# A change to a kernel

A Trainium2 kernel in Tile. Each change is traced through the code before it is run; then its result is given, and at the end why.

## The inputs

From the reference program:

~~~python
D_MODEL = 2048
BATCH = 1
SEQ = 256
DEPTH = 2
DEC_BATCH = 1
DEC_SEQ = 64
PAST_LEN = 512
CHUNK = 64
N_EVEN = (DEPTH + 1) // 2
N_ODD = DEPTH // 2
MLA_HEADS = 8
Q_RANK = 512
KV_RANK = 512
NOPE_DIM = 128
ROPE_DIM = 64
V_DIM = 128
ROPE_THETA = 10000.0
MLA_SCALE = (NOPE_DIM + ROPE_DIM) ** -0.5
MLA_QBLK = 128
MASK_NEG = -1e30
POOL_WINDOWS = (2, 4, 8, 16)
POOL_GROUPS = len(POOL_WINDOWS)
POOL_WIDTH = D_MODEL - MLA_HEADS * V_DIM
POOL_GROUP_DIM = POOL_WIDTH // POOL_GROUPS
POOL_KEEP = max(POOL_WINDOWS) - 1
IN_EVEN = Q_RANK + KV_RANK + ROPE_DIM + POOL_WIDTH
C_HEADS = 16
HEAD_F = 128
HEAD_I = D_MODEL // C_HEADS
C_FDIM = C_HEADS * HEAD_F
C_IDIM = C_HEADS * HEAD_I
IN_ODD = 2 * C_FDIM + 2 * C_IDIM
HGRN_BLK = 32
F_MIN = 1e-30
D_FF = 5632
CONV_W = 3
EPS = 1e-6
kernel_name = "mla_pool_hgrn2_convffn_stream_step"
F32 = jnp.float32
~~~

The reference program's inputs, by name, type and shape:

~~~text
x_prompt: float32 [1, 256, 2048]
x_sample: float32 [1, 64, 2048]
cache_mla_latent: float32 [1, 1, 512, 512]
cache_mla_krope: float32 [1, 1, 512, 64]
state_pool: float32 [1, 1, 15, 1024]
state_hgrn: float32 [1, 1, 16, 128, 128]
state_ffn_conv: float32 [2, 1, 2, 11264]
g_mix: float32 [2, 2048]
g_ffn: float32 [2, 2048]
g_final: float32 [2048]
w_in_a: float32 [1, 2048, 2112]
g_qa: float32 [1, 512]
w_qb: float32 [1, 512, 1536]
g_kva: float32 [1, 512]
w_uk: float32 [1, 512, 8, 128]
w_uv: float32 [1, 512, 8, 128]
w_pool: float32 [1, 4, 256, 256]
pool_scale: float32 [1, 1024]
w_out_a: float32 [1, 2048, 2048]
w_in_c: float32 [1, 2048, 8192]
lb_param: float32 [1, 2048]
g_onorm: float32 [1, 128]
w_out_c: float32 [1, 2048, 2048]
w_up: float32 [2, 2048, 11264]
conv_w: float32 [2, 3, 11264]
conv_b: float32 [2, 11264]
w_down: float32 [2, 5632, 2048]
~~~

## The kernel

This version passes the check below. Parts that the changes do not touch are left out, as marked.

~~~python
import numpy as np
import concourse.bacc as bacc
import concourse.bass as bass
import concourse.tile as tile
from concourse import mybir
from concourse.bass_utils import run_bass_kernel_spmd
F32 = mybir.dt.float32
F32R = mybir.dt.float32r
U8 = mybir.dt.uint8
AF = mybir.ActivationFunctionType
ALU = mybir.AluOpType
AX = mybir.AxisListType
P = 128
D = 2048
KD = D // P
LP, LS = 256, 64
T = LP + LS
PAST = 512
NKEY = T + PAST
DFF = 5632
MFF = DFF // P
QF = 11
NQ = MFF // QF
HEADS = 8
RD = 64
SCALE = (128 + RD) ** -0.5
CHEADS = 16
EPS = 1e-6
F_MIN = 1e-30
WINDOWS = (2, 4, 8, 16)
KEEP = 15
SUB = 8
CH = 8
RAW = 4
AHEAD = 3
NTILES = 6160
V_MIX, V_FFN, V_FIN, V_QA, V_KVA, V_PS, V_LB, V_ON, V_CNT, NV = 0, 32, 64, 80, 84, 88, 96, 112, 113, 129
LEVELS = (1, 2, 4, 8, 16, 32, 64)
class Trunk:
    def __init__(self, nc, tc, io):
        self.nc, self.tc, self.io = nc, tc, io
        self.order = []
        self.uid = 0
        self.pending = []
        self.bgs = []
        self.next_hi = self.next_lo = 0
    def name(self, s="t"):
        self.uid += 1
        return f"{s}{self.uid}"
    def psum(self):
        return self.ps.tile([P, 512], F32, tag="ps", name=self.name("ps"))
    def quad(self, dt=F32):
        return self.qp.tile([P, 4, T], dt, tag="q", name=self.name("q"))
    def tmp(self, tag, shape, dt=F32, bufs=2, pool=None):
        return (pool or self.tp).tile(shape, dt, tag=tag, bufs=bufs, name=self.name(tag))
    def load_chunk(self, c):
        if c * CH >= NTILES:
            return
        t = self.wp.tile([P, CH, P], F32, tag="raw", bufs=RAW, name=self.name("raw"))
        self.nc.sync.dma_start(t, self.io["w"][c].rearrange("p (t m) -> p t m", t=CH))
        self.raw[c] = t
    def split_hi(self, s):
        per = CH // SUB
        c, o = s // per, (s % per) * SUB
        hi = self.wp.tile([P, SUB, P], F32R, tag="whi", bufs=AHEAD + 1, name=self.name("whi"))
        self.nc.scalar.copy(hi, self.raw[c][:, o:o + SUB])
        self.whl[s] = [hi, None]
    def split_lo(self, s):
        per = CH // SUB
        c, o = s // per, (s % per) * SUB
        lo = self.wp.tile([P, SUB, P], F32R, tag="wlo", bufs=AHEAD + 1, name=self.name("wlo"))
        self.nc.vector.tensor_tensor(lo, self.raw[c][:, o:o + SUB], self.whl[s][0].bitcast(F32), op=ALU.subtract)
        self.whl[s][1] = lo
        if o + SUB == CH:
            del self.raw[c]
            self.load_chunk(c + RAW)
    def start_stream(self):
        self.raw, self.whl = {}, {}
        for c in range(RAW):
            self.load_chunk(c)
    def split_ahead(self, hi, lo):
        last = NTILES // SUB - 1
        while self.next_hi <= min(hi, last):
            self.split_hi(self.next_hi)
            self.next_hi += 1
        while self.next_lo <= min(lo, last):
            self.split_lo(self.next_lo)
            self.next_lo += 1
    def next_w(self, key, k, m):
        n = len(self.order)
        self.order.append((key, k, m))
        s, i = divmod(n, SUB)
        if i == 0:
            self.whl.pop(s - 1, None)
            self.split_ahead(s + AHEAD, s + AHEAD - 1)
        if i == 5:
            self.split_ahead(-1, s + AHEAD)
        hi, lo = self.whl[s]
        self.wpos = hi, lo, i
        return hi[:, i], lo[:, i]
    def next_w2(self, key, k, m):
        self.next_w(key, k, m)
        self.next_w(key, k, m + 1)
        hi, lo, i = self.wpos
        assert i % 2 == 1
        return tuple(t[:, i - 1:i + 1].rearrange("p a m -> p (a m)") for t in (hi, lo))
    def later(self, tiles, fn):
        self.pending.append([tiles, fn])
    def flush(self):
        while self.pending:
            todo, self.pending = self.pending, []
            for _, fn in todo:
                fn()
    def tick(self):
        for e in self.pending:
            e[0] -= 1
        due = [e for e in self.pending if e[0] <= 0]
        if due:
            self.pending = [e for e in self.pending if e[0] > 0]
            for e in due:
                e[1]()
        for e in list(self.bgs):
            e[1] -= 1
            if e[1] <= 0:
                self.step_bg(e)
    def add_bg(self, gen, delay):
        self.bgs.append([gen, delay])
    def step_bg(self, e):
        try:
            e[1] = next(e[0])
        except StopIteration:
            self.bgs.remove(e)
    def drain_bg(self):
        while self.bgs:
            self.step_bg(self.bgs[0])
    def mm(self, acc, key, k, m, xs, first, last):
        wh, wl = self.next_w(key, k, m)
        xh, xl = xs
        t = self.nc.tensor
        t.matmul(acc, wh, xh, start=first, stop=False)
        t.matmul(acc, wh, xl, start=False, stop=False)
        t.matmul(acc, wl, xh, start=False, stop=last)
        self.tick()
    def gemm(self, key, ms, ks, xs, evac, first=1, rest=1, tail=0, on_k=None, before=None):
        groups = [ms[:first]]
        i = first
        while i < len(ms):
            groups.append(ms[i:i + rest])
            i += rest
        for gi, g in enumerate(groups):
            accs = [self.psum()[:, :T] for _ in g]
            if gi == 0 and tail:
                steps = [(j, k) for j in range(len(g)) for k in ks[:-tail]]
                steps += [(j, k) for j in range(len(g)) for k in ks[-tail:]]
            else:
                steps = [(j, k) for k in ks for j in range(len(g))]
            for j, k in steps:
                if gi == 0 and on_k is not None and j == 0:
                    on_k(k)
                self.mm(accs[j], key, k, g[j], xs(k), k == ks[0], k == ks[-1])
            if gi == 0 and before is not None:
                before()
            for j, m in enumerate(g):
                evac(m, accs[j])
    def split_scaled(self, hi, lo, src, g, wait=0):
        self.nc.scalar.activation(hi, src, AF.Copy, scale=g)
        self.soon(wait, lambda: self.nc.vector.scalar_tensor_tensor(
            lo, src, g, hi.bitcast(F32), op0=ALU.mult, op1=ALU.subtract))
    def split_plain(self, hi, lo, src, wait=0):
        self.nc.scalar.copy(hi, src)
        self.soon(wait, lambda: self.nc.vector.tensor_tensor(lo, src, hi.bitcast(F32), op=ALU.subtract))
    def soon(self, wait, fn):
        if wait:
            self.later(wait, fn)
        else:
            fn()
    def new_ssq(self):
        return self.cp.tile([P, T], F32, tag="ssq", bufs=2, name=self.name("ssq"))
    def add_sq(self, ssq, src, first, wait=0):
        nc = self.nc
        if first:
            nc.scalar.activation(ssq, src, AF.Square)
        else:
            sq = self.cp.tile([P, T], F32, tag="sq", bufs=2, name=self.name("sq"))
            nc.scalar.activation(sq, src, AF.Square)
            self.soon(wait, lambda: nc.vector.tensor_add(ssq, ssq, sq))
    def std(self, ssq, n):
        p = self.psum()[:, :T]
        self.nc.tensor.matmul(p, self.ones, ssq, start=True, stop=True)
        std = self.cp.tile([P, T], F32, tag="std", bufs=1, name=self.name("std"))
        self.nc.scalar.activation(std, p, AF.Sqrt, bias=self.eps, scale=1.0 / n)
        return std
    def rstd(self, std, tag="rstd", bufs=2):
        r = self.cp.tile([P, T], F32, tag=tag, bufs=bufs, name=self.name(tag))
        self.nc.vector.reciprocal(r, std)
        return r
    def vec(self, i):
        return self.vecs[:, i:i + 1]
    def xt(self, k):
        return self.x[k // 4][:, k % 4]
    def begin_norm(self, gbase):
        self.xh = [self.quad(F32R) for _ in range(4)]
        self.xl = [self.quad(F32R) for _ in range(4)]
        self.ssq = self.new_ssq()
        self.gbase = gbase
    def prep(self, k, wait=2):
        src = self.xt(k)
        self.split_scaled(self.xh[k // 4][:, k % 4], self.xl[k // 4][:, k % 4], src, self.vec(self.gbase + k), wait)
        self.add_sq(self.ssq, src, k == 0, wait)
    def end_norm(self):
        std = self.std(self.ssq, D)
        def end():
            self.r = self.rstd(std)
        self.later(3, end)
    def spread(self, held, evac, start=4, step=4):
        self.later(start, self.end_norm)
        for i, (m, acc) in enumerate(held):
            self.later(start + 7 + step * i, lambda m=m, acc=acc: evac(m, acc))
    def xs(self, k):
        return self.xh[k // 4][:, k % 4], self.xl[k // 4][:, k % 4]
    def add_x(self, m, acc):
        self.nc.vector.tensor_add(self.xt(m), acc, self.xt(m))
    def run(self):
        nc, tc, io = self.nc, self.tc, self.io
        with (
            tc.tile_pool(name="cp", bufs=1) as self.cp,
            tc.tile_pool(name="wp", bufs=1) as self.wp,
            tc.tile_pool(name="qp", bufs=20) as self.qp,
            tc.tile_pool(name="ps", bufs=8, space=bass.MemoryType.PSUM) as self.ps,
        ):
            cp = self.cp
            self.vecs = cp.tile([P, NV], F32, name="vecs")
            nc.scalar.dma_start(self.vecs, io["vecs"])
            self.x = [self.quad() for _ in range(4)]
            nc.scalar.dma_start(self.x[0], io["x"][0])
            self.start_stream()
            for i in range(1, 4):
                nc.scalar.dma_start(self.x[i], io["x"][i])
            self.mats = cp.tile([P, 3, P], F32, name="mats")
            nc.gpsimd.dma_start(self.mats, io["mats"])
            self.ones, self.ident, self.perm = (self.mats[:, i] for i in range(3))
            self.eps = cp.tile([P, 1], F32, name="eps")
            nc.gpsimd.memset(self.eps, EPS)
            self.layer0()
            self.ffn(0, V_MIX + KD)
            self.layer1()
            self.ffn(1, None)
            self.final()
        assert len(self.order) == NTILES, len(self.order)
    def layer0(self):
        nc, tc, io = self.nc, self.tc, self.io
        with tc.tile_pool(name="l0", bufs=1) as self.tp:
            tp = self.tp
            self.latT = tp.tile([P, 4, NKEY], F32, name="latT")
            self.kpe = tp.tile([P, NKEY], F32, name="kpe")
            self.latn = tp.tile([P, 7, 512], F32, name="latn")
            self.rope = tp.tile([P, 2, T], F32, name="rope")
            for dst, src in (
                (self.rope, io["rope"]), (self.latT[:, :, T:], io["latT"]),
                (self.kpe[:, T:], io["kpe"]),
                (self.latn[LS:, 2], io["latn"][LS:, 0]), (self.latn[:, 3:], io["latn"][:, 1:]),
            ):
                nc.gpsimd.dma_start(dst, src)
            with tc.tile_pool(name="l0a", bufs=1) as self.sp:
                ys = self.project()
                self.flush()
            with tc.tile_pool(name="l0b", bufs=1) as self.sp:
                self.attention(ys)
    def project(self):
        nc, io = self.nc, self.io
        poolst = self.sp.tile([P, 8, KEEP], F32, name="poolst")
        poolout = self.sp.tile([P, 8, 2, KEEP], F32, name="poolout")
        nc.gpsimd.dma_start(poolst, io["poolst"])
        self.split_ahead(0, 0)
        self.begin_norm(V_MIX)
        for k in range(3):
            self.prep(k, 0)
        self.split_ahead(1, 1)
        def on_k(k):
            if k + 3 < KD:
                self.prep(k + 3)
        ckv = self.quad()
        st = {}
        def evac_kv(m, acc):
            if m == 0:
                st["ssq"] = self.new_ssq()
            nc.vector.tensor_tensor(ckv[:, m], acc, self.r, op=ALU.mult)
            self.add_sq(st["ssq"], ckv[:, m], m == 0, 2)
        pre = []
        self.gemm("kv", list(range(4)), list(range(KD)), self.xs, lambda m, acc: pre.append((m, acc)), first=4,
                  on_k=on_k)
        self.spread(pre, evac_kv)
        def evac_rope(m, acc):
            kr = self.tmp("kr", [P, T], bufs=1)
            nc.vector.tensor_tensor(kr, acc, self.r, op=ALU.mult)
            self.later(4, lambda: self.rotate(kr, [(self.kpe[:, :T], slice(0, P))]))
            self.later(8, lambda: nc.gpsimd.dma_start(io["o_kpe"], self.kpe[:RD, :T]))
        self.gemm("rope", [0], list(range(KD)), self.xs, evac_rope)
        def lat_std():
            st["std"] = self.std(st["ssq"], 512)
        def lat_norm():
            rkv = self.rstd(st["std"], tag="rkv", bufs=1)
            for m in range(4):
                nc.vector.scalar_tensor_tensor(
                    self.latT[:, m, :T], ckv[:, m], self.vec(V_KVA + m), rkv, op0=ALU.mult, op1=ALU.mult)
            nc.gpsimd.dma_start(io["o_lat"], self.latT[:, :, :T])
            self.lath, self.latl = self.quad(F32R), self.quad(F32R)
            nc.scalar.copy(self.lath[:, :, :LP], self.latT[:, :, :LP])
            self.later(4, lambda: nc.vector.tensor_tensor(
                self.latl[:, :, :LP], self.latT[:, :, :LP], self.lath[:, :, :LP].bitcast(F32), op=ALU.subtract))
        def lat_tr(i, n):
            p = self.psum()
            for m in range(4):
                nc.tensor.transpose(p[:, m * P:(m + 1) * P], self.latT[:, m, i * P:(i + 1) * P], self.ident)
            nc.scalar.copy(self.latn[:n, i], p[:n])
        self.later(16, lat_std)
        self.later(20, lat_norm)
        for i, n in enumerate((P, P, LS)):
            self.later(40 + 4 * i, lambda i=i, n=n: lat_tr(i, n))
        cq = self.quad()
        sq = {}
        def evac_q(m, acc):
            if m == 0:
                sq["ssq"] = self.new_ssq()
                sq["h"], sq["l"] = self.quad(F32R), self.quad(F32R)
            nc.vector.tensor_tensor(cq[:, m], acc, self.r, op=ALU.mult)
            self.add_sq(sq["ssq"], cq[:, m], m == 0, 2)
            self.split_scaled(sq["h"][:, m], sq["l"][:, m], cq[:, m], self.vec(V_QA + m), 2)
        self.gemm("q", list(range(4)), list(range(KD)), self.xs, evac_q)
        def q_std():
            sq["std"] = self.std(sq["ssq"], 512)
        def q_norm():
            self.rq = self.rstd(sq["std"], tag="rq", bufs=1)
        self.later(8, q_std)
        self.later(11, q_norm)
        self.qn = (sq["h"], sq["l"])
        ph = [self.quad(F32R) for _ in range(2)]
        pl = [self.quad(F32R) for _ in range(2)]
        NE = KEEP + LP + KEEP + LS
        def evac_z(m, acc):
            g = m // 2
            w = WINDOWS[g]
            z = self.tmp("z", [P, NE], pool=self.sp)
            nc.gpsimd.memset(z[:, :KEEP], 0.0)
            nc.gpsimd.tensor_copy(z[:, KEEP + LP:2 * KEEP + LP], poolst[:, m])
            nc.vector.tensor_tensor(z[:, KEEP:KEEP + LP], acc[:, :LP], self.r[:, :LP], op=ALU.mult)
            nc.vector.tensor_tensor(z[:, 2 * KEEP + LP:], acc[:, LP:], self.r[:, LP:], op=ALU.mult)
            nc.gpsimd.tensor_copy(poolout[:, m, 0], z[:, LP:LP + KEEP])
            nc.gpsimd.tensor_copy(poolout[:, m, 1], z[:, NE - KEEP:])
            s, h, lo = z, 1, 0
            while h < w:
                n = self.tmp("zs", [P, NE], pool=self.sp)
                nc.vector.tensor_add(n[:, lo + h:], s[:, lo + h:], s[:, lo:NE - h])
                s, lo, h = n, lo + h, 2 * h
            p = self.tmp("p", [P, T], bufs=1, pool=self.sp)
            for a, b, o in ((KEEP, LP, 0), (2 * KEEP + LP, LS, LP)):
                nc.vector.scalar_tensor_tensor(
                    p[:, o:o + b], s[:, a:a + b], 1.0 / w, z[:, a:a + b], op0=ALU.mult, op1=ALU.subtract)
            e = w - 1
            nc.vector.tensor_tensor(p[:, :e], s[:, KEEP:KEEP + e], self.vecs[:, V_CNT:V_CNT + e], op=ALU.mult)
            nc.vector.tensor_tensor(p[:, :e], p[:, :e], z[:, KEEP:KEEP + e], op=ALU.subtract)
            self.split_plain(ph[m // 4][:, m % 4], pl[m // 4][:, m % 4], p, 2)
            if m == 7:
                nc.gpsimd.dma_start(io["o_pool"], poolout)
        self.gemm("z", list(range(8)), list(range(KD)), self.xs, evac_z)
        yh = [self.quad(F32R) for _ in range(2)]
        yl = [self.quad(F32R) for _ in range(2)]
        def evac_p(m, acc):
            self.split_scaled(yh[m // 4][:, m % 4], yl[m // 4][:, m % 4], acc, self.vec(V_PS + m))
        for g in range(4):
            self.gemm(f"pool{g}", [0, 1], [0, 1],
                      lambda k, g=g: (ph[g // 2][:, (2 * g + k) % 4], pl[g // 2][:, (2 * g + k) % 4]),
                      lambda m, acc, g=g: evac_p(2 * g + m, acc))
        def ys(k):
            k -= 8
            return yh[k // 4][:, k % 4], yl[k // 4][:, k % 4]
# ... lines 377 to 385 left out
        for dst, rows in outs:
# ... lines 387 to 391 left out
    def attention(self, yp):
        nc, tc, io = self.nc, self.tc, self.io
        def pool_half(a, b, **kw):
            self.gemm("wo_a", list(range(a, b)), list(range(8, 16)), yp, self.add_x, **kw)
        pool_half(0, 6, first=2, tail=2)
# ... lines 397 to 405 left out
        pt = self.sp.tile([P, 11, P], F32, name="pt")
# ... lines 407 to 411 left out
            def evac_n(m, acc):
                q = self.tmp("qn", [P, T], pool=self.sp)
                nc.vector.tensor_tensor(q, acc, self.rq, op=ALU.mult)
                self.split_plain(qt[:, 0, m % 2], qt[:, 1, m % 2], q)
            def evac_r(m, acc):
                kr = self.tmp("kr", [P, T], bufs=1)
                nc.vector.tensor_tensor(kr, acc, self.rq, op=ALU.mult)
                b = bd[j % 2]
                self.later(5, lambda: self.rotate(
                    kr, [(b[0:64, :, 0:64], slice(0, 64)), (b[64:128, :, 64:128], slice(64, 128))]))
# ... lines 422 to 428 left out
                def evac_l(m, acc, hh=hh):
                    dst = ql[m // 2][:, m % 2, :, hh]
                    src = acc.rearrange("p (c q) -> p c q", q=64)
                    if m % 2:
                        nc.scalar.copy(dst, src)
                    else:
                        nc.vector.tensor_copy(dst, src)
# ... lines 436 to 441 left out
            def norm(u, v, o, n):
                if u == 4:
                    nc.vector.tensor_add(v[:, 4:5], v[:, 4:5], v[:, 5:6])
                nc.vector.reciprocal(v[:, 6:7], v[:, 4:5])
                nc.vector.tensor_scalar_mul(pq[:, o:o + n], pq[:, o:o + n], v[:, 6:7])
# ... lines 447 to 486 left out
        def part_e():
            oq = self.quad(F32R).rearrange("p a t -> p (a t)")[:, :1024].rearrange("p (s c) -> p s c", s=2)
            p = self.psum()
            for r in range(4):
                for kt in range(5):
                    nc.tensor.matmul(p[:, r * P:(r + 1) * P], self.latn[:, 2 + kt, r * P:(r + 1) * P],
                                     pt[:, kt if kt < 4 else 10], start=kt == 0, stop=kt == 4)
            self.split_plain(oq[:, 0], oq[:, 1], p)
            return oq.rearrange("p s (r c) -> p s r c", r=4)
# ... lines 496 to 498 left out
            def three(acc, xh, xl, w, r):
                nc.tensor.matmul(acc, xh, w[0], start=r == 0, stop=False)
                nc.tensor.matmul(acc, xl, w[0], start=False, stop=False)
                nc.tensor.matmul(acc, xh, w[1], start=False, stop=r == 3)
# ... lines 503 to 519 left out
        def part_g(j, v):
            t = self.psum()[:, :P]
            nc.tensor.transpose(t, v[:, 512:640], self.ident)
            for hh in range(2):
# ... lines 524 to 528 left out
                nc.tensor.matmul(y[:, P:], vh[1], ph[:, 8:10, hh], start=False, stop=True)
                hi, lo = yh[h // 4][:, h % 4], yl[h // 4][:, h % 4]
                self.split_plain(hi[:, LP:], lo[:, LP:], t[:, hh * LS:(hh + 1) * LS])
                self.split_plain(hi[:, :LP], lo[:, :LP], y)
        ql = part_a(0)
        pool_half(6, 10)
        pq = part_b(0, ql)
        pool_half(10, 12)
        for j in range(4):
            ql = part_a(j + 1) if j < 3 else None
            if j:
                part_g(j - 1, v)
            part_d(pq)
            if j == 0:
                pool_half(12, KD)
            if j < 3:
                pq = part_b(j + 1, ql)
            oq = part_e()
            v = part_f(j, oq)
        ys = lambda k: (yh[k // 4][:, k % 4], yl[k // 4][:, k % 4])
        accs = [self.psum()[:, :T] for _ in range(4)]
        for k in range(6):
# ... lines 551 to 553 left out
        self.begin_norm(V_FFN)
        def evac(m, acc):
            self.add_x(m, acc)
            self.prep(m)
        acc4 = self.psum()[:, :T]
        for k in range(6):
            self.mm(acc4, "wo_a", k, 4, ys(k), k == 0, False)
        for m in range(4):
            for k in (6, 7):
                self.mm(accs[m], "wo_a", k, m, ys(k), False, k == 7)
            evac(m, accs[m])
        for k in (6, 7):
            self.mm(acc4, "wo_a", k, 4, ys(k), False, k == 7)
        evac(4, acc4)
        self.gemm("wo_a", list(range(5, KD)), list(range(8)), ys, evac)
        self.flush()
    def ffn(self, l, next_g):
        nc, tc, io = self.nc, self.tc, self.io
        with tc.tile_pool(name=f"ffn{l}", bufs=1) as self.tp:
            cw = self.tp.tile([P, 2 * MFF, 6], F32, name=self.name("cw"))
            nc.gpsimd.dma_start(cw, io["conv"][l])
            cs = self.tp.tile([P, 2 * MFF, 2, 2], F32, name=self.name("cs"))
            NE = 4 + T
            held = {}
            def conv(m, acc):
                hx = self.tmp("hx", [P, NE], bufs=4)
                nc.gpsimd.memset(hx[:, 0:2], 0.0)
                nc.gpsimd.tensor_copy(hx[:, 2 + LP:4 + LP], cw[:, m, 4:6])
                nc.vector.tensor_tensor(hx[:, 2:2 + LP], acc[:, :LP], self.r[:, :LP], op=ALU.mult)
                nc.vector.tensor_tensor(hx[:, 4 + LP:], acc[:, LP:], self.r[:, LP:], op=ALU.mult)
                nc.gpsimd.tensor_copy(cs[:, m, 0], hx[:, LP:LP + 2])
                nc.gpsimd.tensor_copy(cs[:, m, 1], hx[:, NE - 2:])
                c = self.tmp("c", [P, NE - 2], bufs=4)
                nc.scalar.activation(c, hx[:, 2:], AF.Identity, bias=cw[:, m, 3:4], scale=cw[:, m, 2:3])
                return hx, c
            def taps(m, hx, c):
                nc.vector.scalar_tensor_tensor(c, hx[:, 1:NE - 1], cw[:, m, 1:2], c, op0=ALU.mult, op1=ALU.add)
                nc.vector.scalar_tensor_tensor(c, hx[:, :NE - 2], cw[:, m, 0:1], c, op0=ALU.mult, op1=ALU.add)
            def evac_up(m, acc):
                hx, c = conv(m, acc)
                def rest_a():
                    taps(m, hx, c)
                    s = self.tmp("sa", [P, NE - 2])
                    nc.scalar.activation(s, c, AF.Silu)
                    held[m] = s
                def rest_b(uh=uh, ul=ul):
                    taps(m, hx, c)
                    s = held.pop(m - MFF)
                    u = self.tmp("u", [P, T])
                    nc.vector.tensor_tensor(u[:, :LP], s[:, :LP], c[:, :LP], op=ALU.mult)
                    nc.vector.tensor_tensor(u[:, LP:], s[:, LP + 2:], c[:, LP + 2:], op=ALU.mult)
                    i = (m - MFF) % QF
                    self.split_plain(uh[i // 4][:, i % 4], ul[i // 4][:, i % 4], u, 2)
                self.later(2, rest_a if m < MFF else rest_b)
            for q in range(NQ):
                uh = [self.quad(F32R) for _ in range(3)]
                ul = [self.quad(F32R) for _ in range(3)]
                ms = [m for j in range(QF) for m in (q * QF + j, MFF + q * QF + j)]
                if q == 0:
                    pre = []
                    def hold(m, acc):
                        pre.append((m, acc))
                    self.gemm(f"up{l}", ms[:4], list(range(KD)), self.xs, hold, first=4)
                    self.spread(pre, evac_up)
                    self.gemm(f"up{l}", ms[4:], list(range(KD)), self.xs, evac_up)
                else:
                    self.gemm(f"up{l}", ms, list(range(KD)), self.xs, evac_up)
                last = q == NQ - 1
                if last:
                    nc.gpsimd.dma_start(io["o_conv"][l], cs)
                    if next_g is not None:
                        self.begin_norm(next_g)
                    else:
                        self.ssq = self.new_ssq()
                def evac_down(m, acc):
                    self.add_x(m, acc)
                    if last:
                        if next_g is not None:
                            self.prep(m)
                        else:
                            self.add_sq(self.ssq, self.xt(m), m == 0)
                us = lambda k, q=q: (uh[(k - q * QF) // 4][:, (k - q * QF) % 4],
                                     ul[(k - q * QF) // 4][:, (k - q * QF) % 4])
                self.gemm(f"down{l}", list(range(KD)), list(range(q * QF, (q + 1) * QF)), us, evac_down,
                          first=2, tail=1)
            self.flush()
    def layer1(self):
        nc, tc, io = self.nc, self.tc, self.io
        with tc.tile_pool(name="l1", bufs=1) as self.tp:
            tp = self.tp
            self.masks = tp.tile([P, 8, P], U8, name="masks")
            t = self.tmp("hs", [P, 8, P], bufs=1)
            nc.gpsimd.dma_start(t, io["masks"])
            nc.gpsimd.tensor_copy(self.masks, t)
            self.qz = tp.tile([P, 2, P], F32, name="qz")
            nc.gpsimd.memset(self.qz, 0.0)
            self.vz = tp.tile([P, 2, P], F32, name="vz")
            nc.gpsimd.memset(self.vz, 0.0)
            lbs = tp.tile([P, 4, CHEADS], F32, name="lbs")
            lb, oml = lbs[:, 0], lbs[:, 1]
            e, rs = lbs[:, 2], lbs[:, 3]
            src = self.vecs[:, V_LB:V_LB + CHEADS]
            nc.vector.tensor_sub(e, src, src)
            nc.scalar.activation(e, e, AF.Exp)
            nc.vector.reciprocal(rs, e)
# ... lines 659 to 661 left out
            nc.vector.tensor_scalar(oml, lb, -1.0, 1.0, op0=ALU.mult, op1=ALU.add)
            self.oh = [self.quad(F32R) for _ in range(4)]
            self.ol = [self.quad(F32R) for _ in range(4)]
            cur = {}
            def evac(i, acc):
                pr, kind, hh = i // 8, i % 8 // 2, i % 2
                d = cur[pr]
                n = ("hf", "hq", "hv", "hg")[kind]
                if not hh:
                    d[n] = self.tmp(n, [P, 2 * T], bufs=2 if kind < 2 else 1)
                t = d[n]
                if not hh:
                    nc.vector.tensor_tensor(t[:, :T], acc, self.r, op=ALU.mult)
                    return
                nc.vector.tensor_tensor(t[:, T + LS:], acc[:, :LP], self.r[:, :LP], op=ALU.mult)
                nc.vector.tensor_tensor(t[:, T:T + LS], acc[:, LP:], self.r[:, LP:], op=ALU.mult)
                if kind == 2:
                    return
                s = self.tmp("hs", [P, 2 * T], bufs=1)
                nc.scalar.activation(s, t, AF.Sigmoid)
                def rest_f():
                    k = d["hk"] = self.tmp("hk", [P, 2 * T], bufs=2)
                    for j in range(2):
                        h, c = 2 * pr + j, slice(j * T, (j + 1) * T)
                        nc.vector.tensor_scalar(s[:, c], s[:, c], oml[:, h:h + 1], lb[:, h:h + 1],
                                                op0=ALU.mult, op1=ALU.add)
                    nc.vector.tensor_scalar_max(t, s, F_MIN)
                    nc.vector.tensor_scalar(k, s, -1.0, 1.0, op0=ALU.mult, op1=ALU.add)
                def rest_qg():
                    nc.vector.tensor_tensor(t, t, s, op=ALU.mult)
                self.later(5, rest_qg if kind else rest_f)
            ks = list(range(KD))
            for pr in range(CHEADS // 2):
                cur[pr] = {}
                ms = [8 * pr + i for i in range(8)]
                if pr == 0:
                    pre = []
                    self.gemm("in_c", ms[:4], ks, self.xs, lambda m, acc: pre.append((m, acc)), first=4)
                    self.spread(pre, evac)
                else:
                    self.gemm("in_c", ms[:4], ks, self.xs, evac)
                self.add_bg(self.hgrn(pr, cur[pr]), 32 if pr == 0 else 11)
                self.gemm("in_c", ms[4:], ks, self.xs, evac)
            ys = lambda k: (self.oh[k // 4][:, k % 4], self.ol[k // 4][:, k % 4])
            self.gemm("wo_c", list(range(KD)), list(range(8)), ys, self.add_x)
            self.drain_bg()
            self.begin_norm(V_FFN + KD)
            def evac2(m, acc):
                self.add_x(m, acc)
                self.prep(m)
            self.gemm("wo_c", list(range(KD)), list(range(8, 16)), ys, evac2)
            self.flush()
    def hgrn(self, pr, d):
        nc, io = self.nc, self.io
        NW = 5
        q, k, f = d["hq"], d["hk"], d["hf"]
        s0 = self.tmp("s0", [P, 2, P], bufs=1)
        nc.gpsimd.dma_start(s0, io["s0"][2 * pr:2 * pr + 2].rearrange("h d v -> d h v"))
        at = self.tmp("at", [P, NW, P], bufs=1)
        nc.gpsimd.memset(at, 0.0)
        def win(t, w):
            return t[:, w * P:(w + 1) * P]
        def five(fn):
            a, b = self.psum(), self.psum()
            for w in range(NW):
                fn(a[:, w * P:(w + 1) * P] if w < 4 else b[:, :P], w)
            return a.rearrange("p (w c) -> p w c", c=P), b[:, :P].rearrange("p (w c) -> p w c", c=P)
        def level(skip=None):
            def one(o, w):
                if w != skip:
                    nc.tensor.matmul(o, win(k, w), win(q, w), start=True, stop=True)
            return five(one)
        def place(i, p, skip=None):
            spans = ((0, 4, 0), (4, 5, 1)) if skip is None else ((0, 2, 0), (3, 4, 0), (4, 5, 1))
            for a, b, j in spans:
                src = p[j][:, a:b] if j == 0 else p[j]
                nc.vector.copy_predicated(at[:, a:b], self.masks[:, i:i + 1].to_broadcast([P, b - a, P]), src)
        def turn(src, name):
            dst = self.tmp(name, [P, NW, P], bufs=1)
            a, b = five(lambda o, w: nc.tensor.transpose(o, win(src, w), self.ident))
            nc.scalar.copy(dst[:, :4], a)
            nc.scalar.copy(dst[:, 4:], b)
            return dst
        p = level()
        yield 2
# ... lines 747 to 750 left out
        for i, hb in enumerate(LEVELS):
            p = level(2 if hb == 64 else None)
            yield 2
            nb = 2 * T // (2 * hb)
            qv, kv = (t.rearrange("p (b two h) -> p b two h", two=2, h=hb) for t in (q, k))
            tv = tot.rearrange("p (b two) -> p b two", two=2)
            for a, b in ((0, 2), (3, 5)) if hb == 64 else ((0, nb),):
                qs, kl = qv[:, a:b, 1], kv[:, a:b, 0]
                nc.vector.tensor_tensor(qs, qs, tv[:, a:b, 0:1].to_broadcast([P, b - a, hb]), op=ALU.mult)
                nc.vector.tensor_tensor(kl, kl, tv[:, a:b, 1:2].to_broadcast([P, b - a, hb]), op=ALU.mult)
            nt = self.tmp(f"tot{hb}", [P, nb], bufs=1)
            nc.vector.tensor_tensor(nt, tv[:, :, 0], tv[:, :, 1], op=ALU.mult)
            place(i + 1, p, 2 if hb == 64 else None)
            if hb == 32:
                ts = nt
            tot = nt
            yield 4
        kt = turn(k, "kt")
        nc.gpsimd.tensor_copy(self.qz[:, 0, :LS], q[:, LP:T])
        nc.gpsimd.tensor_copy(self.qz[:, 1, LS:], q[:, T:T + LS])
        yield 2
        vt = turn(d["hv"], "vt")
        yield 2
        nc.gpsimd.tensor_copy(self.vz[:LS, 0], vt[:LS, 2])
        nc.gpsimd.tensor_copy(self.vz[LS:, 1], vt[LS:, 2])
        yield 4
        sa, sb = self.psum(), self.psum()
# ... lines 778 to 783 left out
        so = self.tmp("so", [P, 2, 2, P], bufs=1)
        nc.scalar.copy(s1, sa[:, :2 * P].rearrange("p (j v) -> p j v", v=P))
        yield 2
        for j in range(2):
            nc.vector.scalar_tensor_tensor(so[:, j, 0], s1[:, j], tot[:, 3 * j + 1:3 * j + 2],
                                           sa[:, (2 + j) * P:(3 + j) * P], op0=ALU.mult, op1=ALU.add)
            nc.vector.scalar_tensor_tensor(so[:, j, 1], s0[:, j], ts[:, 4 + j:5 + j],
                                           sb[:, j * P:(j + 1) * P], op0=ALU.mult, op1=ALU.add)
        nc.gpsimd.dma_start(io["o_hgrn"][2 * pr:2 * pr + 2].rearrange("h d a v -> d h a v"), so)
        yield 3
        def out(o, w):
            nc.tensor.matmul(o, at[:, w], vt[:, w], start=True, stop=w in (0, 3))
            if w in (1, 4):
                nc.tensor.matmul(o, win(q, w), s1[:, w // 3], start=False, stop=True)
            if w == 2:
                for j in range(2):
                    nc.tensor.matmul(o, self.qz[:, j], s0[:, j], start=False, stop=j == 1)
# ... lines 801 to 806 left out
        nc.vector.reduce_sum(st[:, 0, :NW], on, axis=AX.X)
        nc.scalar.activation(st[:, 1, :NW], st[:, 0, :NW], AF.Sqrt, bias=self.eps, scale=1.0 / P)
        yield 5
        nc.vector.reciprocal(st[:, 2, :NW], st[:, 1, :NW])
        for o, a, b in ((oa, 0, 4), (ob, 4, 5)):
            nc.vector.tensor_tensor(on[:, a:b], o, st[:, 2, a:b].unsqueeze(2).to_broadcast([P, b - a, P]), op=ALU.mult)
        yield 5
        ya, yb = five(lambda o, w: nc.tensor.transpose(o, on[:, w], self.ident))
        yield 2
        g = d["hg"].rearrange("p (w c) -> p w c", c=P)
        for y, a, b in ((ya, 0, 4), (yb, 4, 5)):
            nc.vector.scalar_tensor_tensor(g[:, a:b], y, self.vec(V_ON), g[:, a:b], op0=ALU.mult, op1=ALU.mult)
        g = d["hg"]
        parts = []
        for j, (c, o, n) in enumerate(((0, 0, T), (T + LS, 0, LP), (T, LP, LS))):
            h = 2 * pr + (j > 0)
            parts.append((self.oh[h // 4][:, h % 4, o:o + n], self.ol[h // 4][:, h % 4, o:o + n], g[:, c:c + n]))
        for hi, lo, src in parts:
            nc.scalar.copy(hi, src)
        yield 3
        for hi, lo, src in parts:
            nc.vector.tensor_tensor(lo, src, hi.bitcast(F32), op=ALU.subtract)
    def final(self):
        nc, io = self.nc, self.io
        r = self.rstd(self.std(self.ssq, D))
        for i in range(4):
            for j in range(4):
                nc.vector.scalar_tensor_tensor(
                    self.x[i][:, j], self.x[i][:, j], self.vec(V_FIN + 4 * i + j), r, op0=ALU.mult, op1=ALU.mult)
            nc.sync.dma_start(io["o_y"][i], self.x[i])
def constants():
    mats = np.zeros((P, 3, P), np.float32)
    mats[:, 0] = 1.0
    mats[:, 1] = np.eye(P, dtype=np.float32)
    for o in range(P):
        mats[o // 64 * 64 + (o % 64 + 32) % 64, 2, o] = 1.0
    inv = (10000.0 ** (-np.arange(0, RD, 2) / RD)).astype(np.float32)
    pos = np.concatenate([np.arange(LP), PAST + np.arange(LS)]).astype(np.float32)
    ang = (pos[:, None] * inv[None, :]).astype(np.float64)
    c, s = np.cos(ang).astype(np.float32).T, np.sin(ang).astype(np.float32).T
    rope = np.stack([np.concatenate([c, c, c, c]), np.concatenate([-s, s, -s, s])], axis=1)
    a = np.arange(P)
    masks = np.zeros((P, 8, P), np.float32)
    masks[:, 0] = np.eye(P)
    for i, hb in enumerate(LEVELS):
        sb, tb = a[:, None] // hb, a[None, :] // hb
        masks[:, i + 1] = (sb % 2 == 0) & (tb == sb + 1)
    return mats, np.ascontiguousarray(rope), masks
def columns(v):
    return np.asarray(v, np.float32).reshape(-1, P).T
def kernel(x_prompt, x_sample, cache_mla_latent, cache_mla_krope, state_pool, state_hgrn, state_ffn_conv,
           g_mix, g_ffn, g_final, w_in_a, g_qa, w_qb, g_kva, w_uk, w_uv, w_pool, pool_scale, w_out_a,
           w_in_c, lb_param, g_onorm, w_out_c, w_up, conv_w, conv_b, w_down):
    A = np.asarray
    mats, rope, masks = constants()
    xT = np.concatenate([A(x_prompt)[0], A(x_sample)[0]]).T
    cl, ck = A(cache_mla_latent)[0, 0], A(cache_mla_krope)[0, 0]
# ... lines 864 to 869 left out
    mat = {
        "q": wi[:, :512], "kv": wi[:, 512:1024], "rope": np.concatenate([wi[:, 1024:1088]] * 2, axis=1),
        "z": wi[:, 1088:],
        "qb": np.concatenate([wq[:, :, :128].reshape(512, -1), wq[:, :, 128:].reshape(512, -1)], axis=1),
# ... lines 874 to 891 left out
    ins = {
        "x": xT.reshape(4, 4, P, T).transpose(0, 2, 1, 3),
        "vecs": vecs, "mats": mats, "rope": rope, "masks": masks,
        "poolst": sp.T.reshape(8, P, KEEP).transpose(1, 0, 2),
        "latT": cl.T.reshape(4, P, PAST).transpose(1, 0, 2),
        "kpe": np.concatenate([ck.T, ck.T]),
        "latn": latn.reshape(5, P, 512).transpose(1, 0, 2),
        "conv": conv.reshape(2, 6, 2 * MFF, P).transpose(0, 3, 2, 1),
        "s0": A(state_hgrn)[0, 0],
    }
    outs = {
        "o_y": (4, P, 4, T), "o_lat": (P, 4, T), "o_kpe": (RD, T), "o_pool": (P, 8, 2, KEEP),
        "o_conv": (2, P, 2 * MFF, 2, 2), "o_hgrn": (CHEADS, P, 2, P),
    }
    nc = bacc.Bacc("TRN2", target_bir_lowering=False, num_devices=1)
    ins = {n: np.ascontiguousarray(a) for n, a in ins.items()}
    io = {n: nc.dram_tensor(n, a.shape, mybir.dt.from_np(a.dtype), kind="ExternalInput").ap() for n, a in ins.items()}
    io["w"] = nc.dram_tensor("w", (NTILES // CH, P, CH * P), F32, kind="ExternalInput").ap()
    for n, s in outs.items():
        io[n] = nc.dram_tensor(n, s, F32, kind="ExternalOutput").ap()
    with tile.TileContext(nc) as tc:
        with tc.manual_schedule():
            trunk = Trunk(nc, tc, io)
# ... lines 915 to 926 left out
    C = np.ascontiguousarray
# ... lines 928 to 935 left out
~~~

## The check

Each version is built for the chip and then run in the instruction-level simulator with its race detector on. The run must end, and the outputs must be finite and agree with the reference within bounds. A version can fail by a data race, a semaphore race, a deadlock, NaN or inf, wrong values, a read of memory that it has not written, or a refusal by the build. The simulator fills memory that was never written with NaN and refuses most reads of bytes that still belong to an earlier tile. Tile gives a tile its slot at its first write; tiles of one tag take their slots in the order in which the code first writes them, while other ready work may be reordered; a deadlock over slots is found when the kernel is built.

## Change 1, to the kernel above

~~~diff
--- before.py
+++ after.py
@@ -53,12 +53,18 @@
         return self.qp.tile([P, 4, T], dt, tag="q", name=self.name("q"))
     def tmp(self, tag, shape, dt=F32, bufs=2, pool=None):
         return (pool or self.tp).tile(shape, dt, tag=tag, bufs=bufs, name=self.name(tag))
-    def load_chunk(self, c):
+    def load_chunk(self, c, parts=1):
         if c * CH >= NTILES:
             return
         t = self.wp.tile([P, CH, P], F32, tag="raw", bufs=RAW, name=self.name("raw"))
-        self.nc.sync.dma_start(t, self.io["w"][c].rearrange("p (t m) -> p t m", t=CH))
+        src = self.io["w"][c].rearrange("p (t m) -> p t m", t=CH)
+        n = CH // parts
+        for i in range(parts):
+            self.nc.sync.dma_start(t[:, i * n:(i + 1) * n], src[:, i * n:(i + 1) * n])
         self.raw[c] = t
+    def warm(self, func):
+        t = self.cp.tile([P, 1], F32, tag="warm", bufs=1, name=self.name("warm"))
+        self.nc.scalar.activation(t, self.eps, func)
     def split_hi(self, s):
         per = CH // SUB
         c, o = s // per, (s % per) * SUB
@@ -74,10 +80,6 @@
         if o + SUB == CH:
             del self.raw[c]
             self.load_chunk(c + RAW)
-    def start_stream(self):
-        self.raw, self.whl = {}, {}
-        for c in range(RAW):
-            self.load_chunk(c)
     def split_ahead(self, hi, lo):
         last = NTILES // SUB - 1
         while self.next_hi <= min(hi, last):
@@ -212,7 +214,7 @@
         def end():
             self.r = self.rstd(std)
         self.later(3, end)
-    def spread(self, held, evac, start=4, step=4):
+    def spread(self, held, evac, start=4, step=8):
         self.later(start, self.end_norm)
         for i, (m, acc) in enumerate(held):
             self.later(start + 7 + step * i, lambda m=m, acc=acc: evac(m, acc))
@@ -229,18 +231,23 @@
             tc.tile_pool(name="ps", bufs=8, space=bass.MemoryType.PSUM) as self.ps,
         ):
             cp = self.cp
+            self.eps = cp.tile([P, 1], F32, name="eps")
+            nc.gpsimd.memset(self.eps, EPS)
+            self.warm(AF.Sqrt)
             self.vecs = cp.tile([P, NV], F32, name="vecs")
+            self.x = [self.quad() for _ in range(4)]
+            self.raw, self.whl = {}, {}
             nc.scalar.dma_start(self.vecs, io["vecs"])
-            self.x = [self.quad() for _ in range(4)]
-            nc.scalar.dma_start(self.x[0], io["x"][0])
-            self.start_stream()
+            nc.sync.dma_start(self.x[0][:, 0], io["x"][0, :, 0])
+            self.load_chunk(0, 2)
+            for k in range(1, 4):
+                nc.scalar.dma_start(self.x[0][:, k], io["x"][0, :, k])
             for i in range(1, 4):
+                self.load_chunk(i)
                 nc.scalar.dma_start(self.x[i], io["x"][i])
             self.mats = cp.tile([P, 3, P], F32, name="mats")
-            nc.gpsimd.dma_start(self.mats, io["mats"])
+            nc.sync.dma_start(self.mats, io["mats"])
             self.ones, self.ident, self.perm = (self.mats[:, i] for i in range(3))
-            self.eps = cp.tile([P, 1], F32, name="eps")
-            nc.gpsimd.memset(self.eps, EPS)
             self.layer0()
             self.ffn(0, V_MIX + KD)
             self.layer1()
@@ -255,12 +262,11 @@
             self.kpe = tp.tile([P, NKEY], F32, name="kpe")
             self.latn = tp.tile([P, 7, 512], F32, name="latn")
             self.rope = tp.tile([P, 2, T], F32, name="rope")
-            for dst, src in (
+            self.misc = (
                 (self.rope, io["rope"]), (self.latT[:, :, T:], io["latT"]),
                 (self.kpe[:, T:], io["kpe"]),
                 (self.latn[LS:, 2], io["latn"][LS:, 0]), (self.latn[:, 3:], io["latn"][:, 1:]),
-            ):
-                nc.gpsimd.dma_start(dst, src)
+            )
             with tc.tile_pool(name="l0a", bufs=1) as self.sp:
                 ys = self.project()
                 self.flush()
@@ -270,12 +276,25 @@
         nc, io = self.nc, self.io
         poolst = self.sp.tile([P, 8, KEEP], F32, name="poolst")
         poolout = self.sp.tile([P, 8, 2, KEEP], F32, name="poolout")
-        nc.gpsimd.dma_start(poolst, io["poolst"])
-        self.split_ahead(0, 0)
+        def load_misc():
+            for dst, src in (*self.misc, (poolst, io["poolst"])):
+                nc.sync.dma_start(dst, src)
+        self.later(40, load_misc)
         self.begin_norm(V_MIX)
-        for k in range(3):
+        hi = self.wp.tile([P, SUB, P], F32R, tag="whi", bufs=AHEAD + 1, name="whi_first")
+        lo = self.wp.tile([P, SUB, P], F32R, tag="wlo", bufs=AHEAD + 1, name="wlo_first")
+        raw = self.raw[0]
+        self.whl[0] = [hi, lo]
+        self.next_hi = self.next_lo = 1
+        for k, a in ((0, 0), (1, SUB // 2)):
+            c = slice(a, a + SUB // 2)
+            nc.scalar.copy(hi[:, c], raw[:, c])
             self.prep(k, 0)
+            nc.vector.tensor_tensor(lo[:, c], raw[:, c], hi[:, c].bitcast(F32), op=ALU.subtract)
+        del self.raw[0]
+        self.load_chunk(RAW)
         self.split_ahead(1, 1)
+        self.prep(2, 0)
         def on_k(k):
             if k + 3 < KD:
                 self.prep(k + 3)
@@ -625,6 +644,7 @@
                         self.begin_norm(next_g)
                     else:
                         self.ssq = self.new_ssq()
+                        self.later(40, lambda: self.warm(AF.Sqrt))
                 def evac_down(m, acc):
                     self.add_x(m, acc)
                     if last:
@@ -829,11 +849,19 @@
     def final(self):
         nc, io = self.nc, self.io
         r = self.rstd(self.std(self.ssq, D))
-        for i in range(4):
-            for j in range(4):
-                nc.vector.scalar_tensor_tensor(
-                    self.x[i][:, j], self.x[i][:, j], self.vec(V_FIN + 4 * i + j), r, op0=ALU.mult, op1=ALU.mult)
-            nc.sync.dma_start(io["o_y"][i], self.x[i])
+        for k in range(KD):
+            i, j = divmod(k, 4)
+            nc.vector.scalar_tensor_tensor(
+                self.x[i][:, j], self.x[i][:, j], self.vec(V_FIN + k), r, op0=ALU.mult, op1=ALU.mult)
+            if k == 0:
+                nc.sync.dma_start(io["o_y"][0, :, 0], self.x[0][:, 0])
+            elif k % 2 == 0:
+                eng = nc.scalar if k % 4 == 0 else nc.sync
+                for c in ((k - 1, k),) if j else ((k - 1,), (k,)):
+                    ii, jj = divmod(c[0], 4)
+                    eng.dma_start(io["o_y"][ii, :, jj:jj + len(c)], self.x[ii][:, jj:jj + len(c)])
+            elif k == KD - 1:
+                nc.sync.dma_start(io["o_y"][i, :, j], self.x[i][:, j])
 def constants():
     mats = np.zeros((P, 3, P), np.float32)
     mats[:, 0] = 1.0
~~~

### Trace

1. The diff, in order.
- `load_chunk` takes `parts` and cuts its DMA along the eight sub-tiles (tag `raw`); `warm` adds a one-column ScalarE activation into tag `warm`.
- `start_stream` is removed.
- `spread` changes its default `step` from 4 to 8. It holds PSUM accumulators of `kv`, `up{l}` and `in_c`.
- `run` moves `eps` up, splits the `x[0]` load per column tile and moves `mats` to the sync queue.
- The layer-0 input loads become `self.misc`, issued by `later(40, load_misc)`.
- `project` builds split 0 by hand in two halves (tags `whi`, `wlo`).
- `ffn` adds a warm-up at delay 40.
- `final` stores `o_y` in small pieces.

2. `load_chunk(0, 2)`: n = 4, so slices 0:4 and 4:8 cover CH = 8. Other calls have `parts=1`, slice 0:8. The writes are to one `raw` tile, allocated once per call. Closed by `n = CH // parts`.

3. `start_stream` removed: it initialised `raw` and `whl` and loaded chunks 0 to 3. `self.raw, self.whl = {}, {}` stands before `self.load_chunk(0, 2)`, and the loop `for i in range(1, 4)` loads 1, 2 and 3. Same four chunks.

4. `warm` reads `self.eps`, written by the memset just above it. Its output tile is never read. An SBUF-to-SBUF activation with a [P, 1] operand is legal on ScalarE. The later call in `ffn` reads the same `eps`; harmless.

5. Hand split: halves (0:4) and (4:8) of `hi` are written by ScalarE, and `lo` subtracts the matching `hi` half. `next_hi = next_lo = 1`, then `split_ahead(1, 1)` makes split 1. At n = 0 `next_w` calls `split_ahead(3, 2)`, giving four live `whi` tiles against AHEAD + 1 = 4. `del self.raw[0]` and `load_chunk(4)` come after the last read of chunk 0, so the slot is freed by known accessors. `prep` runs for k = 0, 1, 2 before `on_k(0)` does k = 3. Order kept.

6. `load_misc` runs at tick 40 of `kv`, which has 4 × 16 = 64 ticks. Does anything read `rope`, `poolst`, `latn` or the cached `kpe` earlier? The rotation is queued 4 ticks after the rope gemm (tick 84 from the start of `kv`), and `poolst` is read in `evac_z`, later still. The writers precede the readers.

7. `spread` in `project`: count ticks from its call, right after `kv`. `end_norm` runs at 4 and `self.r` is written at 7. The evacuations are `start + 7 + step * i`: 11, 19, 27, 35 (formerly 11, 15, 19, 23). The rope gemm is ticks 1 to 16. Then `self.later(16, lat_std)` falls due at tick 32 and `lat_norm` at 36. Does `lat_std` still see all four squares? m = 0 starts `ssq` at 11; m = 1 adds at 21; m = 2 adds at 29; m = 3 is evacuated at 35 and adds at 37. `std` at tick 32 therefore reads three of the four contributions. `lat_norm` at 36 reads `ckv[:, 3]`, which is written by then, but `rkv` comes from about three quarters of the sum, so `o_lat` is about 15 percent large. That is finite and wrong, on every schedule, because the missing add is later in program order.

8. `spread` in `ffn`: `ms` starts 0, 44, 1, 45. Conv runs at 11, 19, 27, 35 and the rests at 13, 21, 29, 37. m = 2 comes from the next gemm at tick 16 with its rest at 18, and m = 46 at 32 with its rest at 34. Tag `sa` (2 bufs) is allocated for 0 (13), 2 (18), 1 (29), 3 (50). The third needs 0 consumed, done at 21; the fourth needs 2 consumed, done at 34. No cycle, and `held` is filled before each pop.

9. `spread` in `layer1`: evac(0) to evac(3) at 11, 19, 27, 35. `self.add_bg(self.hgrn(pr, cur[pr]), 32 if pr == 0 else 11)` is registered at the same origin, so `hgrn(0)` starts at tick 32. What exists then? `hf`: both halves are written at 11 and 19, and `rest_f` at 24 makes `hk`. `hq`: evac(2) at 27 creates it and writes `t[:, :T]`, columns 0 to 319. evac(3), which writes `t[:, T + LS:]` and `t[:, T:T + LS]`, columns 320 to 639, runs at 35, and `rest_qg` at 40.

10. At tick 32 `hgrn` executes `p = level()`, which issues `nc.tensor.matmul(o, win(k, w), win(q, w), ...)` for w = 0 to 4. Window 2 is columns 256 to 383, window 3 is 384 to 511, window 4 is 512 to 639. From column 320 on, `hq` has no writer yet. Could dependency tracking delay the matmul? A later write in program order cannot order an earlier read; it becomes a write after read. The dictionary lookup `d["hq"]` succeeds, so Python does not stop it. With the old step evac(3) ran at 23 and `rest_qg` at 28, both before 32, which is where the delay of 32 came from.

11. What is in those bytes? This is the first `hq` tile of pool `l1`, opened after pool `ffn0` closed. They either hold an earlier tile's data, which the simulator refuses to give, or were never written. The omitted lines of `hgrn` come after this first `yield`, and those of `layer1` precede the evacuations, so neither can supply the write.

12. PSUM under the longer hold: `in_c` indices 0 to 3 held, 4 and 6 as accumulators, 5 for `std`, 7 and 8 for the first `level`. Index 8 would reuse the slot of index 5, whose one reader is issued at tick 4. A later tile reusing slot 3 waits for evac(3) on VectorE, which depends on matmuls already issued; no cycle shows in the printed lines.

13. `final`: k = 0 stores 0; k = 2 stores 1–2; k = 4 stores 3 and 4 apart; the pattern runs to 13–14 at k = 14, and k = 15 stores the last. Each store follows its multiply. Complete.

14. Weighing: the norm sum of step 7 is certain, but shows only when outputs are compared. The read of step 10 is equally certain and stops the run, or brings in NaN, before any comparison. The forecast is a read of `hq` bytes not yet written, with wrong latents behind it.

Verdict before the run: it reads memory that it has not written, or goes out of bounds (chance of passing: 2 in 100).

### Result

The version read memory that it had not written, or went out of bounds.

~~~text
RuntimeError: Attempt to read data for sbuf tensor hq1924_13820 (id: 1609) accessed memory that's potentially conflicting with
  - latn_102 (line 263, 
~~~

## Trying a fix

Steps 9 to 11 found it: hq1924_13820 (id 1609) is the first `hq`, read by `level()` at tick 32, before evac(3) at 35. Its unwritten columns lie on bytes of latn_102, whose line 263 begins a cut list. Step 7's early `lat_std` is the same slip.

~~~diff
--- before.py
+++ after.py
@@ -333,6 +333,6 @@
                 nc.tensor.transpose(p[:, m * P:(m + 1) * P], self.latT[:, m, i * P:(i + 1) * P], self.ident)
             nc.scalar.copy(self.latn[:n, i], p[:n])
-        self.later(16, lat_std)
-        self.later(20, lat_norm)
+        self.later(24, lat_std)
+        self.later(28, lat_norm)
         for i, n in enumerate((P, P, LS)):
             self.later(40 + 4 * i, lambda i=i, n=n: lat_tr(i, n))
@@ -721,5 +721,5 @@
                 else:
                     self.gemm("in_c", ms[:4], ks, self.xs, evac)
-                self.add_bg(self.hgrn(pr, cur[pr]), 32 if pr == 0 else 11)
+                self.add_bg(self.hgrn(pr, cur[pr]), 44 if pr == 0 else 11)
                 self.gemm("in_c", ms[4:], ks, self.xs, evac)
             ys = lambda k: (self.oh[k // 4][:, k % 4], self.ol[k // 4][:, k % 4])
~~~

`hgrn(0)` now starts at 44, after `rest_qg` at 40. `lat_std` falls at 40, after the last square at 37; `lat_norm` at 44 precedes the low split at 48 and the first transpose at 56. The printed yields put the end of `hgrn(0)` near 120, before `hgrn(1)` at 139, and hv and hg are read before their replacements at 144 and 176. Yields in left-out lines are the remaining risk. Chance of passing: 90 in 100.

The patched version passed the check.

The pass confirms that the first read of `hq` now follows its writers. It does not prove either hunk alone, and the patched version was not run on a chip. The patch cures the fault and keeps `step=8`; it starts `hgrn(0)` twelve ticks later, and `lat_std` and `lat_norm` eight ticks later. The delay of 44 restores the old four-tick gap after `rest_qg`; 40 would already follow it, since `tick` serves `pending` before `bgs`. A smaller step at those two `spread` calls is another place.

## Why change 1 failed

The deciding rule is the check's: the simulator refuses most reads of bytes that still belong to an earlier tile, and this matmul's read of `hq` is one of them. Dependency tracking cannot make a read wait for a write that the code issues later. Only the tick counts protected these lines: the old step put `evac(3)` at 23 and `rest_qg` at 28, before `level()` at 32.

The second fault, in the latent sum, follows the same rule of program order: `lat_std` reads only the adds issued before it. With the old step the last add fell at 25, before 32.

A chip would be harmed: by the code's order the matmul takes stale columns, so later outputs would be wrong (not run).

The trace in hindsight. The forecast was right. Steps 9 and 10 decided it, and they hold: the evacuations at 11, 19, 27 and 35, `rest_qg` at 40, the old 23 and 28, and the column bounds all recount. Step 11 left open whether the bytes were stale or unwritten; the message settles that they conflict with `latn`. That step also placed the omitted `hgrn` and `layer1` lines by position only, without reading them.

Step 7's second fault recounts as well: `lat_std` at 32 precedes the last square's add at 37. The patched version runs it at 40. Its effect in the failing version was not seen, since the run stopped at the read, and no run tested that hunk alone.

To carry over. When a change alters the spacing of deferred callbacks, recount the last one, with its own delay, against every fixed delay counted from the same origin, such as a background generator's start or a statistic's deadline.
